# A change to a kernel

A Trainium2 kernel in raw Bass. Each change is traced through the code before it is run; then its result is given, and at the end why.

## The inputs

From the reference program:

~~~python
D_MODEL = 1024
BATCH = 1
SEQ = 512
DEPTH = 1
MIX_WIDTH = D_MODEL
MLSTM_WIDTH = MIX_WIDTH // 2
ATTN_WIDTH = MIX_WIDTH - MLSTM_WIDTH
MLSTM_HEADS = 4
MLSTM_HEAD_DIM = MLSTM_WIDTH // MLSTM_HEADS
MLSTM_QKV_BLOCK = 4
MLSTM_CONV = 5
MLSTM_CHUNK = 64
ATTN_HEAD_DIM = 64
ATTN_HEADS = ATTN_WIDTH // ATTN_HEAD_DIM
DILATED_PATTERNS = ((128, 1), (512, 4), (2048, 16))
ATTN_BLOCK = 64
REL_BUCKETS = 32
REL_MAX_DIST = 1024
N_EXPERTS = 16
EC_CAPACITY_FACTOR = 2
D_FF_EXPERT = 2 * D_MODEL
NORM_EPS = 1e-6
N_MOD = 6
PROJ_WIDTHS = (MLSTM_WIDTH, MLSTM_WIDTH, MLSTM_HEADS, MLSTM_HEADS, MLSTM_HEADS, MLSTM_HEADS,
               ATTN_WIDTH, ATTN_WIDTH, ATTN_WIDTH)
PROJ_TOTAL = sum(PROJ_WIDTHS)
DEPTH_2 = 2
N_META = 16
CHUNK = 128
PAD = (-N_META) % CHUNK
RET_HEADS = 4
RET_DK = 48
RET_DV = 96
RET_QK = RET_HEADS * RET_DK
RET_W = RET_HEADS * RET_DV
POOL_WINDOWS = (2, 4, 8, 16)
POOL_GROUP = 64
POOL_W = len(POOL_WINDOWS) * POOL_GROUP
FOX_HEADS = 6
FOX_DH = 64
def setup_inputs(seed=0):
    out = dict(first_inputs(seed))
    for name, value in second_inputs(seed + 1).items():
        if name != "x":
            out[name + "_2"] = value
    return out
def setup_inputs(seed=0):
    import zlib
    import numpy as np
    out = dict(_drawn_inputs(seed))
    spreads = {}
    factors = {'b_ada': 2.781,
     'norm1_g': 7.167,
     'conv_b': 5.921,
     'b_igate': 8.0,
     'mlstm_norm_g': 8.0,
     'mlstm_skip': 8.0,
     'q_norm_g': 8.0,
     'k_norm_g': 8.0,
     'rel_bias': 4.047,
     'norm2_g': 7.776,
     'b_router': 8.0,
     'ln_emb_g_2': 5.21,
     'ln_emb_b_2': 5.007,
     'ret_gn_g_2': 8.0,
     'ln1_g_2': 3.84,
     'ln1_b_2': 3.758,
     'ln2_g_2': 4.111,
     'ln2_b_2': 3.891}
    for name, (base, spread) in spreads.items():
        noise = np.random.default_rng([zlib.crc32(name.encode()), seed]).standard_normal(out[name].shape)
        drawn = base * np.exp(spread * noise) if base else spread * noise
        out[name] = jnp.asarray(drawn.astype(out[name].dtype))
    for name, factor in factors.items():
        out[name] = (out[name] * factor).astype(out[name].dtype)
    return out
~~~

## The kernel

This version passes the check below. Parts that the changes do not touch are left out, as marked.

~~~python
import math
from contextlib import ExitStack
import numpy as np
import concourse.bass as bass
from concourse import mybir
F32 = mybir.dt.float32
FR = mybir.dt.float32r
ALU = mybir.AluOpType
ACT = mybir.ActivationFunctionType
AX_X = mybir.AxisListType.X
P = 128
S = 512
D = 1024
KC = D // P
TT = S // P
SLOT = 4096
NSLOT = 6
MH, MD = 4, 128
GATE_AT, GATE_W = (0, 64), 104
AH, AD = 8, 64
TAPS = 5
NE, CAP, DFE = 16, 64, 2048
# ... lines 23 to 26 left out
GROUP = 37
# ... lines 28 to 30 left out
META = 16
L2 = S + META
LAYERS = 2
RH, RK, RV = 4, 48, 96
FH, FD = 6, 64
# ... lines 36 to 44 left out
class Plan:
    def __init__(self, stages, base=0):
        self.first, self.size, self.base, self.total = {}, {}, base, 0
        self.start = base
        for name, n in stages:
            assert name not in self.first
            self.first[name], self.size[name] = self.total, n
            self.total += n
    def layer(self, l):
        p = Plan([], self.base)
        p.first, p.size, p.total = self.first, self.size, self.total
        p.start = l * self.total + self.base
        return p
    def count(self, stage, i=None):
        return self.start + (self.first[stage] + (self.size[stage] if i is None else i + 1))
    def claim(self, pe, banks, freed, stage, i):
        n = self.first[stage] + i
        if self.base or n >= len(banks):
            pe.wait_ge(freed, self.start + (n + 1 - len(banks)))
        return banks[(n + (self.start if self.base else 0)) % len(banks)]
    def take(self, eng, banks, filled, stage, i):
        n = self.first[stage] + i
        eng.wait_ge(filled, self.start + (n + 1))
        return banks[(n + (self.start if self.base else 0)) % len(banks)]
def program(nc, a, out):
    with ExitStack() as ctx:
# ... lines 71 to 74 left out
        vpsum = ctx.enter_context(nc.psum_tensor("vpsum", [P, 4, 512], F32))
# ... lines 76 to 91 left out
        HR = 2 * KC * L2 + P - META
# ... lines 93 to 144 left out
        negc = share(1056, L2, rows=FH)
# ... lines 146 to 150 left out
        ident = sb("ident", [P, P])
# ... lines 152 to 195 left out
        v_filled, v_freed = sem("v_filled"), sem("v_freed")
        a_filled, a_freed = sem("a_filled"), sem("a_freed")
# ... lines 198 to 220 left out
        Q_W, K_W, V_W, XM_W, O_W = range(5)
# ... lines 222 to 229 left out
        SLOT_OF = {name: place % NSLOT for name, place, _ in LOADS}
# ... lines 231 to 316 left out
        def rows528(start, n, of=body):
# ... lines 318 to 322 left out
        H, h_hi, h_lo = rows528(0, KC), rows528(4224, KC, stream_r), rows528(0, KC, stream_r)
# ... lines 324 to 329 left out
        mixT, mix_lo, mix_hi = rows528(ML0, KC), rows528(ML0 - HR, KC, work_r), rows528(MH0 - HR, KC, work_r)
# ... lines 331 to 334 left out
        otok, sgr = tokens(T0 + 5888, RH * RV), rows528(T0 + 7808, 3)
        groups20 = body[:, T0 + 5888:T0 + 7808].rearrange("p (g v) -> p g v", v=RV)
        VF_W = FH * FD + FH
        vf, cbb = tokens(T0 + 9392, VF_W), rows528(T0 + 11342, 2)
        qf, kf = rows528(T0, 3), rows528(T0 + 1584, 3)
# ... lines 340 to 349 left out
        opart = rows528(C0, 6)
# ... lines 351 to 353 left out
        colsL = sb("colsL", [P, GROUP])
        GN, PS, LN1G, LN1B, LN2G, LN2B = 0, 3, 5, 13, 21, 29
# ... lines 356 to 362 left out
        vpair = [vpsum[:, 2 * i:2 * i + 2, :] for i in range(2)]
        apair = [apsum[:, 2 * i:2 * i + 2, :] for i in range(2)]
        def flat(b):
            return b.rearrange("p a x -> p (a x)")
        def halves(x):
            return x.rearrange("p (a x) -> p a x", a=2)
        HW = L2 // 2
        def cols(x, whole):
            return x[:, 0:S] if whole else halves(x)
# ... lines 372 to 381 stand in the diff
        def part_columns(x, k, whole):
# ... lines 383 to 396 stand in the diff
        VF = Plan([("out", 2 * TT)], base=VL.layer(LAYERS).start)
        VS = 258
        in_units = [*([("w_in_2", RK * (RH * k + h), 64, 0) for h in range(RH)] for k in range(2)),
                    [("w_in_2", 384, 192, 0), ("w_in_2", 2176, 66, 0)], [("w_in_2", 576, 192, 0), ("w_in_2", 2242, 66, 0)],
# ... lines 401 to 407 stand in the diff
        USED = in_used + [(VL, "op", 2 * i + 1) for i in range(4)]
        FFN_U, DOWN_U = [], []
        for g in range(2):
            FFN_U.append(len(UNITS))
            UNITS += [[("w_ffn1_2", P * (HALF_F * g + i), P, 0), ("w_ffn3_2", P * (HALF_F * g + i), P, 0)] for i in range(HALF_F)]
            USED += [(VL, f"fu{g}", i) for i in range(HALF_F)]
            DOWN_U.append(len(UNITS))
            UNITS += [[("w_ffn2_2", P * m, P, HALF_F * P * g)] for m in range(KC)]
            USED += [(VL, f"dn{g}", m) for m in range(KC)]
        LU = len(UNITS)
# ... lines 418 to 424 left out
        def unit_part(l, n, high, of=wring_r):
            words = unit_rows(n) * sum(cols for _, _, cols, _ in UNITS[n])
            return of[:, unit_slot(l, n), HALF2 * high:HALF2 * high + words]
        def unit_view(l, n, high, of=wring_r):
            return unit_part(l, n, high, of).rearrange("p (c n) -> p c n", c=unit_rows(n))
        loaded2 = [sem(f"loaded2_{i}") for i in range(NSLOT2)]
        const2_in, meta_in, pw_in, par_done = sem("const2_in"), sem("meta_in"), sem("pw_in"), sem("par_done")
# ... lines 432 to 434 left out
        o_rms, o_normed = sem("o_rms"), sem("o_normed")
        f_ln, pooled = sem("f_ln"), sem("pooled")
# ... lines 437 to 443 left out
        part_filled, part_freed, part_set = sem("part_filled"), sem("part_freed"), sem("part_set")
# ... lines 445 to 455 left out
        def _(sp):
# ... lines 457 to 484 left out
            def layer_unit(l, n):
                slot, at = unit_slot(l, n), 0
# ... lines 487 to 491 left out
                else:
                    before = l * LU + n - NSLOT2
                    plan, stage, i = USED[before % LU]
# ... lines 495 to 511 left out
        def _(pool):
# ... lines 513 to 529 left out
            for k in range(2):
                for q in range(2):
                    for d in range(2):
                        at = GATE_AT[k] + 32 * q + 4 * d
# ... lines 534 to 571 left out
            def output_part(h):
                i, k = h // 4, h % 2
                at, words = SLOT_OF[f"out{i}"], slice(2048 * k, 2048 * k + 2048)
# ... lines 575 to 635 left out
            for l in range(LAYERS):
                for g in range(4):
# ... lines 638 to 641 left out
                    pool.dma_start(pwL[r:r + 64, g // 2, r:r + 64],
                                   bass.AP(a["pool_w_2"].tensor, offset, [[64, 64], [1, 64]])).then_inc(pw_in, 16)
                VLl, ALl = VL.layer(l), AL.layer(l)
                pool.wait_ge(a_filled, ALl.count("ro3"))
                link(pool.memset(upad[:, :, 0:PADW], 0.0))
                pool.wait_ge(a_freed, ALl.count("u"))
                def mean(rows, c, s, last=False):
# ... lines 649 to 651 left out
                    if last:
                        minus.then_inc(pooled, 1)
# ... lines 654 to 656 left out
                link(pool.tensor_tensor(sumA[:, :, 1:W_], upad[:, :, 1:W_], upad[:, :, 0:W_ - 1], ALU.add))
                link(pool.tensor_tensor(sumB[high, 3:W_], sumA[high, 0, 3:W_], sumA[high, 0, 1:W_ - 2], ALU.add))
                mean(low, 0, sumA[:, 0, :])
                mean(high, 0, sumB)
                link(pool.tensor_tensor(sumB[:, 3:W_], sumA[:, 1, 3:W_], sumA[:, 1, 1:W_ - 2], ALU.add))
                link(pool.tensor_tensor(sumA[:, 1, 7:W_], sumB[:, 7:W_], sumB[:, 3:W_ - 4], ALU.add))
                link(pool.tensor_tensor(sumB[high, 15:W_], sumA[high, 1, 15:W_], sumA[high, 1, 7:W_ - 8], ALU.add))
# ... lines 664 to 672 stand in the diff
                    pieces = [slice(512 * j, 512 * j + 512) for j in range(4)]
                    for piece in pieces:
                        cut = pool.tensor_copy(unit_part(l, n, True)[:, piece].bitcast(FR), unit_part(l, n, False, wring)[:, piece])
                    cut.then_inc(w_high, 1)
                    pool.wait_ge(w_high, LU * l + n + 1)
# ... lines 678 to 683 stand in the diff
                    pool.dma_start(decay, a["const_decay"]).then_inc(const2_in, 16)
                    pool.dma_start(cosT, a["const_cos"]).then_inc(const2_in, 16)
                    pool.dma_start(sinT, a["const_sin"]).then_inc(const2_in, 16)
        @block.scalar
        def _(act):
# ... lines 689 to 698 left out
            def take(stage, i=0):
                return A.take(act, abank, a_filled, stage, i)
# ... lines 701 to 705 left out
            act.activation(rms1[:], take("ms1p")[:, :], ACT.Copy).then_inc(a_freed, 1)
            b = take("ms1")
            act.activation(rms1[:], b[:, :], ACT.Sqrt, bias=eps1[:, 0:1], scale=1.0 / D).then_inc(a_freed, 1)
            def input_high(i):
                at = SLOT_OF[f"in{i}"]
                act.wait_ge(loaded[at], 16 * NTH[f"in{i}"])
                if HIGH_FREE[i] is not None:
                    act.wait_ge(*HIGH_FREE[i])
                act.activation(ring_r[:, HIGH_SLOT[i], :].bitcast(FR), ring[:, at, :], ACT.Copy).then_inc(in_high, 1)
# ... lines 715 to 769 left out
            for u in range(AU + 1):
# ... lines 771 to 775 left out
                if u < AU:
                    for e in range(2):
                        act.wait_ge(v_freed, V.count(f"logits{u}", e))
                        x, at = weight[:, u % 3, e, :], 2 * (u % 2) + e
# ... lines 780 to 786 left out
            for c in range(2 * MH):
                b = take("qkm", c)
                act.activation((qm if c < MH else km)[:, c % MH, :], b[:, :], ACT.Copy,
                               scale=1.0 if c < MH else 1.0 / math.sqrt(MD)).then_inc(a_freed, 1)
# ... lines 791 to 910 left out
            for l in range(LAYERS):
                VLl, ALl = VL.layer(l), AL.layer(l)
                def take(stage, i=0):
                    return ALl.take(act, apair, a_filled, stage, i)
                def mix_high(c):
                    act.activation(mix_hi[:, c, :].bitcast(FR), mixT[:, c, :], ACT.Copy).then_inc(m_high, 1)
                weights_high(l, 3)
                for j in range(4):
                    b, freed = (take("rawq", j), a_freed) if j < 2 else (VLl.take(act, vpair, v_filled, "rawk", j - 2), v_freed)
                    act.activation(halves(raw[j // 2][:, j % 2, :]), b[:, :, 0:HW], ACT.Copy).then_inc(freed, 1)
                weights_high(l, 4)
                for t in range(5):
                    b = take("vab", t)
                    act.activation(vr[:, t, :].rearrange("p (a c) -> p a c", a=2), b[:, :, 0:192], ACT.Copy)
                    act.activation(vf[:, t, 0:132].rearrange("p (a c) -> p a c", a=2), b[:, :, 192:VS], ACT.Copy).then_inc(a_freed, 1)
                    if t == 1:
                        weights_high(l, 5)
                for t in range(5):
                    act.activation(vf[:, t, 132:VF_W], take("vc", t)[:, 0, 0:VS], ACT.Copy).then_inc(a_freed, 1)
# ... lines 930 to 937 left out
                def gate_rows(h):
                    act.activation(halves(sgr[:, h, :]), take(f"gr{h}")[:, :, 0:HW], ACT.Silu).then_inc(a_freed, 1)
                def retained_out(h):
                    b = flat(take(f"ro{h}"))
                    act.activation(otok[:, 0:TT, RV * h:RV * h + RV], b[:, 0:TT * RV].rearrange("p (t v) -> p t v", t=TT), ACT.Copy)
                    act.activation(otok[0:META, TT, RV * h:RV * h + RV], b[0:META, TT * RV:5 * RV], ACT.Copy).then_inc(a_freed, 1)
# ... lines 944 to 952 left out
                for i in range(2):
                    b = take("u", i)
                    act.activation(upad[:, i, 2 * META:2 * META + HW], b[:, 0, 0:HW], ACT.Copy)
# ... lines 956 to 985 stand in the diff
                        for e in range(2):
                            act.wait_ge(turn_filled[e], n + 1)
                            dst = fprobT[e][:, P * i:P * i + 3 * P * i + P].rearrange("p (t x) -> p t x", x=P)[:, 0::3, :] if i else \
                                fprobT[e][:, 0:P].rearrange("p (t x) -> p t x", x=P)
                            act.activation(dst, abank[e][:, 0:P * (i + 1)].rearrange("p (t x) -> p t x", x=P), ACT.Copy).then_inc(turn_freed[e], 1)
                    m = metas_before(l, u)
                    w = P if i < TT else META
                    act.wait_ge(turnM_filled, m + 1)
                    for e in range(2):
                        last = act.activation(metaT[e][0:META, P * i:P * i + w], abank[2][0:META, P * e:P * e + w], ACT.Copy)
                    last.then_inc(turnM_freed, 1)
                def heads_out(pr):
                    act.wait_ge(fo_filled, FP * l + pr + 1)
                    act.activation(mix_hi[:, 5 + pr, 0:S].bitcast(FR), abank[3][:, :], ACT.Copy).then_inc(m_high, 1)
# ... lines 1000 to 1006 stand in the diff
                    for e in range(2):
                        act.wait_ge(v_freed, VLl.count(f"fs{u}", e))
# ... lines 1009 to 1017 stand in the diff
                act.wait_ge(w_high, LU * l + OP_U + 4)
                last = l == LAYERS - 1
                warm_root(2 * l + 1)
                for c in range(KC):
                    act.wait_ge(v_freed, VLl.count("op", c))
# ... lines 1023 to 1025 left out
                norm(ALl, 0, norm_index(l, 0), colsL[:, LN1B:LN1B + KC], h_hi, last, lambda: weights_high(l, FFN_U[0] + 2))
                def hidden_high(g, n):
                    act.wait_ge(v_freed, VLl.count(f"fu{g}", n))
                    act.activation(hid_hi[:, n, 0:S if last else L2].bitcast(FR), hidden[:, n, 0:S if last else L2], ACT.Copy).then_inc(hid_high, 1)
                for g in range(2):
# ... lines 1031 to 1038 left out
                    for m in range(KC):
# ... lines 1040 to 1042 left out
                        if g == 1:
                            act.wait_ge(v_freed, VLl.count("dn1", m))
# ... lines 1045 to 1047 left out
        def _(dve):
# ... lines 1049 to 1055 left out
            def take(stage, i=0):
                return V.take(dve, vbank, v_filled, stage, i)
# ... lines 1058 to 1107 left out
            at = SLOT_OF[f"in{Q_W}"]
# ... lines 1109 to 1184 left out
            def inverse(u):
                dve.wait_ge(exp_done, 2 * u + 2)
                at = 2 * (u % 2)
# ... lines 1188 to 1201 left out
            for u in range(AU + 2):
                if 1 <= u <= AU:
                    inverse(u - 1)
                if u < AU:
# ... lines 1206 to 1208 left out
                    for e in range(2):
                        if u >= 3:
                            dve.wait_ge(turn_full[e], u - 2)
                        dve.tensor_tensor_reduce(out=weight[:, u % 3, e, :], in0=take(f"logits{u}", e)[:, :], in1=bias[:, pr % 2, e, P * qt:P * qt + S],
                                                 scale=1.0, scalar=3e38, op0=ALU.add, op1=ALU.min,
# ... lines 1214 to 1322 left out
            def select(n, e):
                def flat(x):
                    return x.rearrange("p t a c -> p t (a c)")
# ... lines 1326 to 1354 left out
            def norm(plan, k, src, gain, n, bias=None, whole=False):
# ... lines 1356 to 1358 left out
                def scale(c):
# ... lines 1360 to 1393 left out
            def weights_low(l, n):
                if l == LAYERS:
                    return
                dve.wait_ge(w_high, LU * l + n + 1)
                dve.tensor_tensor(unit_part(l, n, False).bitcast(FR), unit_part(l, n, False, wring), unit_part(l, n, True), ALU.subtract).then_inc(w_low, 1)
# ... lines 1399 to 1405 left out
            for l in range(LAYERS):
                VLl, ALl = VL.layer(l), AL.layer(l)
                def take(stage, i=0):
                    return VLl.take(dve, vpair, v_filled, stage, i)
# ... lines 1410 to 1413 left out
                def mix_low(c):
                    dve.wait_ge(m_high, MIXES * l + c + 1)
                    dve.tensor_tensor(mix_lo[:, c, :].bitcast(FR), mixT[:, c, :], mix_hi[:, c, :], ALU.subtract).then_inc(m_low, 1)
                dve.wait_ge(const2_in, 16 * (5 + 3 * l))
                for j in range(4):
# ... lines 1419 to 1424 left out
                    dve.tensor_tensor((qr, kr)[j // 2][:, j % 2, :], rtmp[:, 0, :], raw_j, ALU.add).then_inc(rot_done, 1)
                for n in range(4, 7):
                    weights_low(l, n)
                dve.wait_ge(a_freed, ALl.count("vc"))
                f_in, f_abs, f_out = (fst[:, k, :].rearrange("p (t h) -> p t h", t=5) for k in range(3))
                dve.tensor_tensor(f_in, vf[:, :, FH * FD:VF_W], bfb[:, l, :].rearrange("p (o h) -> p o h", o=1).broadcast_to([P, 5, FH]), ALU.add).then_inc(f_sum, 1)
# ... lines 1431 to 1451 left out
                dve.tensor_copy(negc, flat(take("negc"))[0:FH, 0:L2]).then_inc(v_freed, 1)
                weights_low(l, 10)
                def by_group(x):
                    return x.rearrange("p (g o) -> p g o", o=1).broadcast_to([P, 20, RV])
                dve.wait_ge(a_freed, ALl.count(f"ro{RH - 1}"))
# ... lines 1457 to 1460 left out
                dve.reduce_sum(gst[:, 1, :], squares20, AX_X).then_inc(o_var, 1)
                dve.wait_ge(o_rms, l + 1)
                link(dve.reciprocal(gst[:, 3, :], gst[:, 2, :]))
# ... lines 1464 to 1479 stand in the diff
                    f = PART_OF[u]
                    m, k = PARTS[f]
                    x = part_columns(opart[:, m - FIRST_PART, :], k, last)
                    dve.wait_ge(part_set, (KC - FIRST_PART) * l + m - FIRST_PART + 1)
                    dve.wait_ge(part_filled, len(PARTS) * l + f + 1)
                    dve.scalar_tensor_tensor(x, x, ALPHA, abank[3][:, 0:w // 2], ALU.mult, ALU.add).then_inc(part_freed, 1)
                def heads_out(pr):
                    dve.wait_ge(m_high, MIXES * l + 5 + 2 * pr + 1)
                    dve.tensor_tensor(mix_lo[:, 5 + pr, 0:S].bitcast(FR), abank[3][:, :], mix_hi[:, 5 + pr, 0:S], ALU.subtract).then_inc(fo_freed, 1)
                    dve.wait_ge(m_high, MIXES * l + 5 + 2 * pr + 2)
# ... lines 1490 to 1497 stand in the diff
                    for e in range(2):
                        b = flat(take(f"fs{u}", e))
                        dve.tensor_tensor_reduce(out=flog[0:n, u % 2, e, 0:wide], in0=b[0:n, 0:wide], in1=cbb[0:n, e, 0:wide], scale=1.0,
                                                 scalar=3e38, op0=ALU.add, op1=ALU.min,
                                                 accum_out=ast[0:n, 2 * (u % 2) + e, 0:1]).then_inc(v_freed, 1)
                    for e in range(2):
                        dve.wait_ge(fprob_done, 2 * (len(FOX) * l + u) + e + 1)
                        at = 2 * (u % 2) + e
# ... lines 1506 to 1514 stand in the diff
                    link(dve.tensor_tensor(X[:, m, 0:w], h_lo[:, m, 0:w], h_hi[:, m, 0:w], ALU.add))
                for m in range(KC):
                    if m < FIRST_PART:
                        residual(m)
                        dve.scalar_tensor_tensor(cols(X[:, m, :], last), cols(X[:, m, :], last), ALPHA, bank(take("op", m), last),
                                                 ALU.mult, ALU.add).then_inc(v_freed, 1)
                    else:
                        dve.tensor_tensor(cols(X[:, m, :], last), cols(opart[:, m - FIRST_PART, :], last), bank(take("op", m), last), ALU.add).then_inc(v_freed, 1)
                    if m in (5, 7):
                        dve.wait_ge(w_low, LU * l + OP_U + 4)
# ... lines 1525 to 1530 left out
                for g in range(2):
                    for n in range(HALF_F):
                        weights_low(l, FFN_U[g] + n + 3)
                        b = take(f"fu{g}", n)
                        dve.wait_ge(a_freed, ALl.count(f"fg{g}", n))
# ... lines 1536 to 1539 left out
                    for m in range(KC):
# ... lines 1541 to 1544 left out
                        if g == 0:
                            dve.scalar_tensor_tensor(x, x, ALPHA, bank(b, last), ALU.mult, ALU.add).then_inc(v_freed, 1)
                        else:
                            dve.tensor_tensor(x, x, bank(b, last), ALU.add).then_inc(v_freed, 1)
# ... lines 1549 to 1558 left out
        def _(pe):
            def vclaim(stage, i=0):
                return V.claim(pe, vbank, v_freed, stage, i)
            def aclaim(stage, i=0):
                return A.claim(pe, abank, a_freed, stage, i)
            def weights(name):
                pe.wait_ge(loaded[SLOT_OF[name]], 16 * NTH[name])
                return chunks(ring[:, SLOT_OF[name], :])
# ... lines 1567 to 1734 left out
            for h in range(MH):
                if h + 1 < MH:
                    memory_scores(h + 1)
                for t in range(TT):
                    for d in range(2):
# ... lines 1740 to 1745 left out
                        for jt in tiles:
                            at = (t - jt if d == 0 else t) * P
# ... lines 1748 to 1843 left out
            def up(e, j, banks):
                for r in range(4):
                    w = expert_weights(e, j + r)
                    for c in range(2):
                        for g in range(2):
                            for blk in range(2):
                                at = DFE * c + 1024 * g + 512 * blk
# ... lines 1851 to 1951 left out
            for l in range(LAYERS):
                VLl, ALl = VL.layer(l), AL.layer(l)
                def vclaim(stage, i=0):
                    return VLl.claim(pe, vpair, v_freed, stage, i)
                def aclaim(stage, i=0):
                    return ALl.claim(pe, apair, a_freed, stage, i)
                def weights(n):
                    pe.wait_ge(w_low, LU * l + n + 1)
                    return unit_view(l, n, True).bitcast(FR), unit_view(l, n, False).bitcast(FR)
                def terms(w, hi, lo):
                    return (w[0], hi), (w[0], lo), (w[1], hi)
                def project(b, w, col, hi, lo, ready=None, whole=False, of=None, opened=0):
                    chunks = w[0].shape[1]
                    for c in of or range(chunks):
                        if ready is not None:
                            ready(c)
                        for i, (w_, x) in enumerate(terms(w, hi, lo)):
                            for dst, x_ in columns(b, x[:, c, :], whole):
                                last = pe.matmul(dst, w_[:, c, col:col + P], x_.bitcast(FR),
                                                 start=c == opened and i == 0, stop=c == chunks - 1 and i == 2)
                    return last
# ... lines 1973 to 1978 left out
                def turn(b, src, i):
                    for t in range(TT):
                        pe.transpose(b[:, P * t:P * t + P], src[:, t, P * i:P * i + P], ident[:])
                    return pe.transpose(b[:, S:L2], src[0:META, TT, P * i:P * i + P], ident[0:META, 0:META])
# ... lines 1983 to 2033 left out
                def gate_sums():
# ... lines 2035 to 2038 left out
                    for t, x0, x1 in ((0, 0, P), (1, 0, P), (2, 0, P), (3, 0, P - META), (3, P - META, P)):
                        at = b[0:FH, META + P * t + x0:META + P * t + x1]
# ... lines 2041 to 2044 left out
                    pe.matmul(b[0:FH, 0:META], meta, tri1[:, 0:META], start=True, stop=True).then_inc(v_filled, 1)
                def retained(h):
                    b = flat(aclaim(f"ro{h}"))
                    pe.wait_ge(v_freed, VLl.count(f"rs{h // 2}"))
# ... lines 2049 to 2061 left out
                front, back = range(KC // 2), range(KC // 2, KC)
# ... lines 2063 to 2066 left out
                gate_rows(b, 0, back).then_inc(a_filled, 1)
# ... lines 2068 to 2072 left out
                gate_rows(b, 1, back).then_inc(a_filled, 1)
# ... lines 2074 to 2078 left out
                retained(2)
                retained(3)
                for i in range(2):
# ... lines 2082 to 2108 stand in the diff
                    b = [flat(vclaim(f"fs{u}", e)) for e in range(2)]
                    at = P * i
                    for x0, x1 in ((0, min(w, S)), (S, w)):
                        if x1 > x0:
                            for e in range(2):
                                rows = slice(64 * e, 64 * e + 64)
                                pe.matmul(b[e][0:n, x0:x1], qf[rows, pr, at:at + n], kf[rows, pr, x0:x1], start=True, stop=False)
# ... lines 2116 to 2123 left out
                def turns(u):
                    pr, i = FOX[u]
                    n, t0, m = fox_width(i)[0], turns_before(l, u), metas_before(l, u)
                    for e in range(2):
                        pe.wait_ge(fnorm_done, 2 * (len(FOX) * l + u) + e + 1)
# ... lines 2129 to 2139 left out
                def values(pr):
                    o, m = abank[3], (FU + 1) * (FP * l + pr + 1) - 1
                    if FP * l + pr >= 1:
                        pe.wait_ge(fo_freed, FP * l + pr)
                    pe.wait_ge(part_freed, parts_before(l, FU * (pr + 1) + 1))
                    pe.wait_ge(turnM_freed, m)
                    for t in range(TT):
                        for e in range(2):
                            pe.wait_ge(turn_freed[e], TT * (FP * l + pr + 1))
                            hv = slice(FD * (2 * pr + e), FD * (2 * pr + e) + FD)
                            pe.matmul(o[64 * e:64 * e + 64, P * t:S], vf[:, t, hv], fprobT[e][:, 4 * P * t:3 * P * t + S], start=t == 0, stop=False)
                    for x0, x1, dst in ((0, S, o), (S, L2, abank[2][:, 2 * P:2 * P + META])):
                        for e in range(2):
                            hv = slice(FD * (2 * pr + e), FD * (2 * pr + e) + FD)
                            last = pe.matmul(dst[64 * e:64 * e + 64, :], vf[0:META, TT, hv], metaT[e][0:META, x0:x1], start=x0 == S, stop=True)
                        last.then_inc(fo_filled if x0 == 0 else turnM_filled, 1)
# ... lines 2156 to 2162 stand in the diff
                        pe.wait_ge(part_freed, parts_before(l, u))
                    for c in range(EARLY):
                        pe.wait_ge(m_low, EARLY * l + c + 1)
                        for j, (w_, x) in enumerate(terms(w, mix_hi, mix_lo)):
                            x_ = part_columns(x[:, c, :], k, l == LAYERS - 1)
                            last = pe.matmul(abank[3][:, 0:x_.shape[1]], w_[:, c, P * (m % 2):P * (m % 2) + P], x_.bitcast(FR),
                                             start=c == 0 and j == 0, stop=c == EARLY - 1 and j == 2)
                    last.then_inc(part_filled, 1)
                end = l == LAYERS - 1
                def output(b, m, chunks):
                    return project(b, weights(OP_U + m // 2), P * (m % 2), mix_hi, mix_lo, whole=end, of=chunks, opened=0 if m < FIRST_PART else EARLY)
# ... lines 2174 to 2180 stand in the diff
                        early_part(u)
# ... lines 2182 to 2191 stand in the diff
                turns(len(FOX) - 1)
                first.append(vclaim("op", 1))
                output(first[1], 1, range(2))
                values(FP - 1)
                output(first[1], 1, range(2, EARLY))
                pe.wait_ge(fo_freed, FP * (l + 1))
                pe.wait_ge(turnM_freed, (FU + 1) * FP * (l + 1))
                for m in range(KC):
                    if m < FIRST_PART:
                        output(first[m], m, range(EARLY, KC)).then_inc(v_filled, 1)
                    else:
                        output(vclaim("op", m), m, range(EARLY, KC)).then_inc(v_filled, 1)
                    if m == 4:
                        banks = first_moments(ALl, 0, X, xsq, norm_index(l, 0), lambda c: pe.wait_ge(v_freed, VLl.count("op", c)), l == LAYERS - 1)
                last_moments(ALl, 0, banks, X, xsq, norm_index(l, 0), lambda c: pe.wait_ge(v_freed, VLl.count("op", c)), end)
# ... lines 2207 to 2210 left out
                side_by_side(outputs, h_hi, h_lo, lambda c: pe.wait_ge(h_low, KC * norm_index(l, 0) + c + 1), end)
                for g in range(2):
                    for n in range(2 if g == 0 else 0, HALF_F):
                        w = weights(FFN_U[g] + n)
                        project(aclaim(f"fg{g}", n), w, 0, h_hi, h_lo, whole=end).then_inc(a_filled, 1)
                        project(vclaim(f"fu{g}", n), w, P, h_hi, h_lo, whole=end).then_inc(v_filled, 1)
                    for m in range(KC):
                        first = (lambda c: pe.wait_ge(hid_low, FC * l + HALF_F * g + c + 1)) if m == 0 else None
                        project(vclaim(f"dn{g}", m), weights(DOWN_U[g] + m), 0, hid_hi, hid_lo, first, end).then_inc(v_filled, 1)
                        if g == 1 and m == 4:
                            banks = first_moments(ALl, 1, X, xsq, norm_index(l, 1), lambda c: pe.wait_ge(v_freed, VLl.count("dn1", c)), end)
                last_moments(ALl, 1, banks, X, xsq, norm_index(l, 1), lambda c: pe.wait_ge(v_freed, VLl.count("dn1", c)), end)
# ... lines 2223 to 2240 left out
    count = sum(((n % dil == 0) & (n // dil <= win // (2 * dil))).astype(np.int64) for win, dil in ((128, 1), (512, 4), (2048, 16)))
    table[32] = np.where(count > 0, np.log(np.maximum(count, 1)), -1e30)
    return table
def block2_tables():
# ... lines 2245 to 2258 left out
    rot = np.zeros((P, P))
# ... lines 2260 to 2281 left out
~~~

## The check

Each version is built for the chip and then run in the instruction-level simulator with its race detector on. The run must end, and the outputs must be finite and agree with the reference within bounds. A version can fail by a data race, a semaphore race, a deadlock, NaN or inf, wrong values, a read of memory that it has not written, or a refusal by the build. The simulator fills memory that was never written with NaN and refuses most reads of bytes that still belong to an earlier tile.

## Change 1, to the kernel above

~~~diff
--- before.py
+++ after.py
@@ -372,10 +372,10 @@
         def bank(b, whole):
             return b[:, 0, :] if whole else b[:, :, 0:HW]
         FP, FU, MIXES = FH // 2, 5, 5 + FH
-        FOX = [(pr, i) for pr in range(FP) for i in (TT, 0, 1, 2, 3)]
+        FOX = [(pr, i) for pr in range(FP) for i in (3, 2, 1, 0, TT)]
         EARLY, FIRST_PART = 5, 2
         PARTS = [(m, k) for m in range(FIRST_PART, KC) for k in range(2)]
-        PART_OF = {u: f for f, u in enumerate(u for u, (_, i) in enumerate(FOX) if i != 0)}
+        PART_OF = {u: f for f, u in enumerate(u for u in range(len(FOX)) if u % FU != 1)}
         assert len(PARTS) == len(PART_OF)
         def parts_before(l, u):
             return len(PARTS) * l + sum(v < u for v in PART_OF)
@@ -383,14 +383,14 @@
             return x[:, S // 2 * k:S // 2 * k + S // 2] if whole else halves(x)[:, k, :]
         def fox_v():
             for u, (pr, i) in enumerate(FOX):
-                if i == TT and pr >= 1:
+                if u % FU == 0 and pr >= 1:
                     yield f"cb{pr}", 2
                 yield f"fs{u}", 2
         VE = Plan([("meta", 1)], base=V.count("rankE"))
         def moments(k):
             return [(f"sum{k}", 1), (f"sq{k}", 1), (f"tok{k}", 1), (f"mean{k}", 1), (f"rstd{k}", 1)]
         AE = Plan(moments("E"), base=A.count("h2tok"))
-        VL = Plan([("rawk", 2), ("rot", 4)] + [(f"rs{j}", 5) for j in range(RH // 2)] + [("negc", 1), ("qf", 2), ("cb0", 2), ("qfl", 1), ("rt", 3)]
+        VL = Plan([("rawk", 2), ("rot", 4)] + [(f"rs{j}", 5) for j in range(RH // 2)] + [("negc", 1), ("rt", 3), ("qf0", 1), ("cb0", 1), ("qf1", 1), ("cb0e", 1), ("qfl", 1)]
                   + list(fox_v()) + [("op", KC)] + [st for g in range(2) for st in ((f"fu{g}", HALF_F), (f"dn{g}", KC))], base=VE.count("meta"))
         AL = Plan([("rawq", 2), ("vab", 5), ("vc", 5)] + [(st, 1) for st in ("gr0", "gr1", "ro0", "ro1", "gr2", "ro2", "ro3")]
                   + [("u", 2), ("kf", 3), ("pm", 2)] + moments(0) + [("fg0", HALF_F), ("fg1", HALF_F)] + moments(1), base=AE.count("rstdE"))
@@ -401,7 +401,7 @@
                     [("w_in_2", 2308, VS, 0)], [("w_in_2", 768, 256, 0)], [("w_in_2", 1024, 256, 0)], [("w_in_2", 1280, 128, 0), ("w_in_2", 2048, 128, 0)],
                     [("w_in_2", 1792, 256, 0)], [("w_in_2", 1408, 256, 0)], [("w_in_2", 1664, 128, 0)]]
         in_used = [(AL, "rawq", 1), (VL, "rawk", 1), (AL, "vab", 4), (AL, "vab", 4), (AL, "vc", 4), (AL, "gr1", 0), (AL, "u", 0),
-                   (AL, "kf", 0), (AL, "kf", 2), (VL, "qf", 1), (VL, "qfl", 0)]
+                   (AL, "kf", 0), (AL, "kf", 2), (VL, "qf1", 0), (VL, "qfl", 0)]
         G_U, K_U2, Q_U2, OP_U = 5, 7, 9, len(in_units)
         KEY_PAIRS = (2, 0, 1)
         UNITS = in_units + [[("w_out_2", 256 * i, 256, 0)] for i in range(4)]
@@ -664,9 +664,6 @@
                 mean(low, 1, sumA[:, 1, :])
                 mean(high, 1, sumB, last=True)
                 pool.wait_ge(pooled, l + 1)
-                for i in range(KC - FIRST_PART):
-                    m = FIRST_PART + i
-                    pool.tensor_tensor(opart[:, i, :], h_lo[:, m, :], h_hi[:, m, :], ALU.add).then_inc(part_set, 1)
                 for n in range(OP_U + 1, OP_U + 4):
                     pool.wait_ge(w_low, LU * l + n)
                     pool.wait_ge(loaded2[unit_slot(l, n)], 16 * unit_loads(l, n))
@@ -678,6 +675,10 @@
                     for piece in pieces:
                         cut = pool.tensor_tensor(unit_part(l, n, False)[:, piece].bitcast(FR), unit_part(l, n, False, wring)[:, piece], unit_part(l, n, True)[:, piece], ALU.subtract)
                     cut.then_inc(w_low, 1)
+                    if n == OP_U + 1:
+                        for i in range(KC - FIRST_PART):
+                            m = FIRST_PART + i
+                            pool.tensor_tensor(opart[:, i, :], h_lo[:, m, :], h_hi[:, m, :], ALU.add).then_inc(part_set, 1)
                 pool.wait_ge(w_low, LU * l + OP_U + 4)
                 if l < LAYERS - 1:
                     pool.wait_ge(v_freed, VLl.count("op"))
@@ -956,30 +957,38 @@
                     act.activation(upad[:, i, META:2 * META], b[:, 1, HW - META:HW], ACT.Copy)
                     act.activation(upad[:, i, 2 * META + HW:META + L2], b[:, 1, 0:HW - META], ACT.Copy).then_inc(a_freed, 1)
                 weights_high(l, 10)
+                def keys_out(n):
+                    i, b = KEY_PAIRS[n], take("kf", n)
+                    act.activation(kf[:, i, META:META + HW], b[:, 0, 0:HW], ACT.Copy)
+                    act.activation(kf[:, i, 0:META], b[:, 1, HW - META:HW], ACT.Copy)
+                    act.activation(kf[:, i, META + HW:L2], b[:, 1, 0:HW - META], ACT.Copy).then_inc(a_freed, 1)
+                def bias_copied(stage, at, e):
+                    b = VLl.take(act, vpair, v_filled, stage, at)
+                    act.activation(halves(cbb[:, e, :]), b[:, :, 0:HW], ACT.Copy).then_inc(v_freed, 1)
+                def key_bias_copied(pr):
+                    for e in range(2):
+                        bias_copied(f"cb{pr}", e, e)
+                def pool_mixed(i):
+                    act.activation(mixT[:, 3 + i, :], flat(take("pm", i))[:, 0:L2], ACT.Copy, scale=colsL[:, PS + i:PS + i + 1]).then_inc(a_freed, 1)
+                    act.wait_ge(a_freed, ALl.count("pm", i))
+                    mix_high(3 + i)
+                keys_out(0)
                 act.wait_ge(o_centered, l + 1)
                 act.activation(squares20, groups20, ACT.Square).then_inc(o_sq, 1)
                 act.wait_ge(o_var, l + 1)
                 act.activation(gst[:, 2, :], gst[:, 1, :], ACT.Sqrt, bias=eps2[:, 0:1], scale=1.0 / RV).then_inc(o_rms, 1)
-                for n, i in enumerate(KEY_PAIRS):
-                    b = take("kf", n)
-                    act.activation(kf[:, i, META:META + HW], b[:, 0, 0:HW], ACT.Copy)
-                    act.activation(kf[:, i, 0:META], b[:, 1, HW - META:HW], ACT.Copy)
-                    act.activation(kf[:, i, META + HW:L2], b[:, 1, 0:HW - META], ACT.Copy).then_inc(a_freed, 1)
-                def key_bias_copied(pr):
-                    for e in range(2):
-                        b = VLl.take(act, vpair, v_filled, f"cb{pr}", e)
-                        act.activation(halves(cbb[:, e, :]), b[:, :, 0:HW], ACT.Copy).then_inc(v_freed, 1)
-                act.wait_ge(v_freed, VLl.count("qf"))
-                key_bias_copied(0)
+                keys_out(1)
+                keys_out(2)
                 weights_high(l, OP_U)
                 for i in range(3):
                     act.wait_ge(v_freed, VLl.count("rt", i))
                     mix_high(i)
-                for i in range(2):
-                    act.activation(mixT[:, 3 + i, :], flat(take("pm", i))[:, 0:L2], ACT.Copy, scale=colsL[:, PS + i:PS + i + 1]).then_inc(a_freed, 1)
-                for i in range(2):
-                    act.wait_ge(a_freed, ALl.count("pm", i))
-                    mix_high(3 + i)
+                pool_mixed(0)
+                act.wait_ge(v_freed, VLl.count("qf0"))
+                bias_copied("cb0", 0, 0)
+                pool_mixed(1)
+                act.wait_ge(v_freed, VLl.count("qf1"))
+                bias_copied("cb0e", 0, 1)
                 def turned(u):
                     n, i = turns_before(l, u), FOX[u][1]
                     if i < TT:
@@ -1000,7 +1009,7 @@
                     act.wait_ge(turnM_filled, (FU + 1) * (FP * l + pr + 1))
                     act.activation(mix_hi[:, 5 + pr, S:L2].bitcast(FR), abank[2][:, 2 * P:2 * P + META], ACT.Copy).then_inc(m_high, 1)
                 for u, (pr, i) in enumerate(FOX):
-                    if i == TT and pr >= 1:
+                    if u % FU == 0 and pr >= 1:
                         key_bias_copied(pr)
                         turned(u - 1)
                     n, w = fox_width(i)
@@ -1009,9 +1018,9 @@
                         x = flog[0:n, u % 2, e, 0:w]
                         act.activation(x, x, ACT.Exp, bias=ast[0:n, 2 * (u % 2) + e, 0:1], scale=-1.0,
                                        accum_out=ast[0:n, 2 * (u % 2) + e, 2:3]).then_inc(fprob_done, 1)
-                    if u >= FU + 1 and i == 0:
+                    if u >= FU + 1 and u % FU == 1:
                         heads_out(pr - 1)
-                    if i != TT:
+                    if u % FU:
                         turned(u - 1)
                 turned(len(FOX) - 1)
                 heads_out(FP - 1)
@@ -1464,16 +1473,20 @@
                 dve.tensor_tensor(groups20, groups20, by_group(gst[:, 3, :]), ALU.mult).then_inc(o_normed, 1)
                 def query(i, stage, at):
                     dve.tensor_scalar(halves(qf[:, i, :]), take(stage, at)[:, :, 0:HW], -1.0 / math.sqrt(FD), None, ALU.mult).then_inc(v_freed, 1)
-                query(0, "qf", 0)
-                query(1, "qf", 1)
-                weights_low(l, OP_U)
-                dve.wait_ge(v_freed, VLl.count("cb0"))
-                query(2, "qfl", 0)
                 for i in range(3):
                     dve.scalar_tensor_tensor(mixT[:, i, :], flat(take("rt", i))[:, 0:L2], colsL[:, GN + i:GN + i + 1], sgr[:, i, :],
                                              ALU.mult, ALU.mult).then_inc(v_freed, 1)
-                for c in range(EARLY):
-                    mix_low(c)
+                weights_low(l, OP_U)
+                mix_low(0)
+                mix_low(1)
+                query(0, "qf0", 0)
+                mix_low(2)
+                mix_low(3)
+                dve.wait_ge(v_freed, VLl.count("cb0"))
+                query(1, "qf1", 0)
+                mix_low(4)
+                dve.wait_ge(v_freed, VLl.count("cb0e"))
+                query(2, "qfl", 0)
                 last = l == LAYERS - 1
                 w = S if last else L2
                 def part_out(u):
@@ -1490,8 +1503,8 @@
                     dve.tensor_tensor(mix_lo[:, 5 + pr, S:L2].bitcast(FR), abank[2][:, 2 * P:2 * P + META], mix_hi[:, 5 + pr, S:L2], ALU.subtract).then_inc(turnM_freed, 1)
                 for u, (pr, i) in enumerate(FOX):
                     n, wide = fox_width(i)
-                    dve.wait_ge(v_freed, VLl.count(f"cb{pr}"))
-                    if i == TT:
+                    dve.wait_ge(v_freed, VLl.count(f"cb{pr}" if pr else "cb0e"))
+                    if u % FU == 0:
                         part_out(u)
                     if u >= 2:
                         dve.wait_ge(turnM_filled, metas_before(l, u - 2) + 1)
@@ -1506,9 +1519,9 @@
                         link(dve.reciprocal(ast[0:n, at, 3:4], ast[0:n, at, 2:3]))
                         x = flog[0:n, u % 2, e, 0:wide]
                         dve.tensor_scalar(x, x, ast[0:n, at, 3:4], None, ALU.mult).then_inc(fnorm_done, 1)
-                    if 1 <= i < TT:
+                    if u % FU >= 2:
                         part_out(u)
-                    if u >= FU + 1 and i == 0:
+                    if u >= FU + 1 and u % FU == 1:
                         heads_out(pr - 1)
                 heads_out(FP - 1)
                 def residual(m):
@@ -2082,27 +2095,36 @@
                     project(aclaim("u", i), weights(G_U + 1 + i), P * (1 - i), h_hi, h_lo).then_inc(a_filled, 1)
                 for n, i in enumerate(KEY_PAIRS):
                     project(aclaim("kf", n), weights(K_U2 + (n + 1) // 2), P * ((n + 1) % 2), h_hi, h_lo).then_inc(a_filled, 1)
+                def bias_row(stage, at, pr, e):
+                    b = vclaim(stage, at)
+                    for k in range(2):
+                        last = pe.matmul(b[:, k, 0:HW], ident[0:FH, 2 * pr + e:2 * pr + e + 1].broadcast_to([FH, P]), halves(negc)[:, k, :], start=True, stop=True)
+                    last.then_inc(v_filled, 1)
                 def key_bias(pr):
                     for e in range(2):
-                        b = vclaim(f"cb{pr}", e)
-                        for k in range(2):
-                            last = pe.matmul(b[:, k, 0:HW], ident[0:FH, 2 * pr + e:2 * pr + e + 1].broadcast_to([FH, P]), halves(negc)[:, k, :], start=True, stop=True)
-                        last.then_inc(v_filled, 1)
-                for i in range(2):
-                    project(vclaim("qf", i), weights(Q_U2), P * i, h_hi, h_lo).then_inc(v_filled, 1)
-                pe.wait_ge(v_freed, VLl.count("negc"))
-                key_bias(0)
-                project(vclaim("qfl"), weights(Q_U2 + 1), 0, h_hi, h_lo).then_inc(v_filled, 1)
-                for i in range(3):
-                    b = flat(vclaim("rt", i))
-                    pe.wait_ge(o_normed, l + 1)
-                    turn(b, otok, i).then_inc(v_filled, 1)
-                for i in range(2):
+                        bias_row(f"cb{pr}", e, pr, e)
+                def pool_mix(i):
                     b = flat(aclaim("pm", i))
-                    pe.wait_ge(pooled, l + 1)
-                    pe.wait_ge(pw_in, 64 * (l + 1))
+                    if i == 0:
+                        pe.wait_ge(pooled, l + 1)
+                        pe.wait_ge(pw_in, 64 * (l + 1))
                     pe.matmul(b[:, 0:S], pwL[:, i, :], sumA[:, i, 2 * META:META + L2], start=True, stop=True)
                     pe.matmul(b[:, S:L2], pwL[:, i, :], sumA[:, i, META:2 * META], start=True, stop=True).then_inc(a_filled, 1)
+                pe.wait_ge(o_normed, l + 1)
+                for i in range(3):
+                    turn(flat(vclaim("rt", i)), otok, i).then_inc(v_filled, 1)
+                project(vclaim("qf0"), weights(Q_U2), 0, h_hi, h_lo).then_inc(v_filled, 1)
+                pool_mix(0)
+                b = vclaim("qf1")
+                project(b, weights(Q_U2), P, h_hi, h_lo, of=front)
+                pe.wait_ge(v_freed, VLl.count("negc"))
+                bias_row("cb0", 0, 0, 0)
+                project(b, weights(Q_U2), P, h_hi, h_lo, of=back).then_inc(v_filled, 1)
+                pool_mix(1)
+                b = vclaim("qfl")
+                project(b, weights(Q_U2 + 1), 0, h_hi, h_lo, of=front)
+                bias_row("cb0e", 0, 0, 1)
+                project(b, weights(Q_U2 + 1), 0, h_hi, h_lo, of=back).then_inc(v_filled, 1)
                 def scores(u):
                     pr, i = FOX[u]
                     n, w = fox_width(i)
@@ -2156,7 +2178,7 @@
                 def early_part(u):
                     pr, i = FOX[u]
                     m, k = PARTS[PART_OF[u]]
-                    drained, w = FP * l + pr - (i == TT and pr >= 1), weights(OP_U + m // 2)
+                    drained, w = FP * l + pr - (u % FU == 0 and pr >= 1), weights(OP_U + m // 2)
                     if drained >= 1:
                         pe.wait_ge(fo_freed, drained)
                     if parts_before(l, u) >= 1:
@@ -2174,7 +2196,7 @@
                 pe.wait_ge(a_freed, ALl.count("pm"))
                 pe.wait_ge(mask_done, 2)
                 for u, (pr, i) in enumerate(FOX):
-                    if i == TT:
+                    if u % FU == 0:
                         if pr >= 1:
                             key_bias(pr)
                             turns(u - 1)
@@ -2182,10 +2204,10 @@
                         scores(u)
                     else:
                         scores(u)
-                        if u >= FU + 1 and i == 0:
+                        if u >= FU + 1 and u % FU == 1:
                             values(pr - 1)
                         turns(u - 1)
-                        if i >= 1:
+                        if u % FU >= 2:
                             early_part(u)
                 first = [vclaim("op", 0)]
                 output(first[0], 0, range(EARLY))
~~~

### Trace

1. Hunks in order.
 - FOX becomes (3,2,1,0,TT) per pair; PART_OF, fox_v and the loop tests move from tile numbers to `u % FU`.
 - VL: `negc, qf(2), cb0(2), qfl, rt(3)` becomes `negc, rt(3), qf0, cb0, qf1, cb0e, qfl`.
 - in_used: unit 9 is now released by `qf1`.
 - Pool: the six opart adds move behind unit OP_U+1.
 - ACT: keys_out(0) moves ahead of the `o_centered` wait; bias copies and pm copies interleave.
 - DVE: rt goes first, then mix_low mixed with queries.
 - PE: o_normed wait and rt turns first, then qf0, pm0, qf1 around cb0, pm1, qfl around cb0e.

2. Plan size. Old part: 1+2+2+1+3 = 9. New part: 1+3+1+1+1+1+1 = 9. `total` and the layer parity of the two vpair slots do not change.

3. Do v_filled increments follow plan order? Let qf0 have index a, cb0 a+1, qf1 a+2, cb0e a+3, qfl a+4. PE claims qf1 first and runs chunks 0-3, then `bias_row("cb0", 0, 0, 0)` increments, then the back half increments for qf1. Order of increments: a, a+1, a+2. The qfl/cb0e pair gives a+3, a+4. The order matches.

4. Does an open accumulation lose its bits? qf1 sits in slot a mod 2 and cb0 in the other, so their two-bank groups are distinct. The `start=True` of bias_row clears only its own banks. `start=c == opened and i == 0` is true only at chunk 0 in front; back runs from 4 to 7 and stops at 7. The groups are whole.

5. Claims. qf1 waits for freed a+1 (qf0), cb0 for a (rt2), cb0e for a+2 (cb0), qfl for a+3 (qf1). Each is the previous user of the same slot.

6. v_freed has two writers, ACT and DVE. DVE frees rt0-2 and qf0. ACT waits `VLl.count("qf0")` and frees cb0. DVE waits `count("cb0")` and frees qf1. ACT waits `count("qf1")` and frees cb0e. DVE waits `count("cb0e")` and frees qfl. The chain is total, so a count cannot be met by the wrong increment.

7. Is there a cycle among the four engines?
 - PE fills kf0, kf1; kf2 reuses kf0's slot, which keeps_out(0), properly keys_out(0), frees before ACT waits on o_centered.
 - PE then waits o_normed. DVE needs o_sq and o_rms from ACT; neither needs rt, and kf1 comes after o_rms in ACT. No cycle.
 - DVE does rt0-2; rt2's claim needs rt0 freed, already done in DVE order.
 - `weights_low(l, OP_U)` needs w_high for unit 11, which ACT issues after keys_out(2).
 - mix_low(0), (1) need mix_high(0), (1), after rt. query(0) frees qf0. mix_low(3) needs pool_mixed(0); PE issues pm0 before qf1. mix_low(4) needs pm1, issued after qf1's back half and before qfl. ACT reaches it after cb0. Every wait points backwards.

8. Could unit 11's load wait for qf, now that DVE needs it before query(0)? The load waits for unit 11 - NSLOT2. NSLOT2's line is left out, but `weights_high(l, 3)` stands before ACT takes rawq, whose fill releases unit 0, so four units are likely resident together. With four slots unit 11 waits for unit 7, `kf` 0. Units 12, 13 and 14 would wait for kf2, qf1 and qfl, which do not depend on the Pool cuts. With four slots the question closes.

9. Pool. Unit 12 waits w_low LU*l+12, given by DVE's moved weights_low(OP_U). After its cut come six opart adds. part_out(0) waits part_set 1, and early_part(0) waits w_low 13 through `weights`; both are met without unit 13. All six part_set values are waited for by the part_outs before the op stage writes X. The delayed reads stay ordered.

10. Scores. fs0,0 has index a+5 and its claim waits freed a+4; fs0,1 waits a+5, which is qfl. Both claims precede the matmuls, so all three qf rows are written. kf is ordered by `pe.wait_ge(a_freed, ALl.count("pm"))`. DVE reads cbb after `cb0e`, hence both e rows.

11. fprobT order. Tile i writes blocks i+3t for t = 0..i; i=3 spans ten blocks, four picked (3, 6, 9, 12). values reads 4t to 3t+3, so writing order within the pair is irrelevant. metaT for TT is now last; values(0) waits turnM_freed 5, which is all five turns, and turn_freed 4.

12. Does pair 1's first tile, now i=3, overwrite fprobT still read by values(0)? At u=6 PE does scores(6), values(0), turns(5). turned(5) waits turn_filled from turns(5), and TensorE matmuls complete in program order by the Trainium skill's TensorE page. The overwrite comes after the reads. At u=14 only meta remains, and values(2) waits turnM_freed 17.

13. Parts. u % 5 != 1 gives u = 0,2,3,4,5,7,8,9,10,12,13,14: twelve, equal to PARTS. These are the old positions. values(0) waits parts_before(l,6) = 5, and part_out(5) stands before fs5 on DVE.

14. turns_before and metas_before are left out. They are called with u; the printed lines do not show whether they assume TT first, so nothing is concluded against them.

15. keys_out(0) writes kf row 2, T0+2640 to T0+3168, before squares20 is written. The place of squares20 is left out. A 1920-word buffer at T0 would end at T0+1920, short of row 2; elsewhere it is not visible. Rows 0 and 1 are still written after o_var, and qf after the variance chain.

16. mixT, mix_lo and mix_hi rows are now written while PE still reads h_hi/h_lo for the queries. Those h rows are read later still by opart and residual, so they cannot share bytes with mix. negc is also read later, by pairs 1 and 2.

17. No fault follows from the printed lines. The riskiest access is the early kf row 2 write; its fill is ordered by `take("kf", n)`, though its neighbours in memory are unprinted. The reordered v_freed chain is closed by `dve.wait_ge(v_freed, VLl.count("cb0e"))`. The forecast is a pass.

Verdict before the run: it passes the check (chance of passing: 82 in 100).

### Result

The version passed the check. It also gave the right result on a Trainium2 chip.

## Why change 1 passed

A near version failed with a data race:

~~~text
PsumBankConflict: PSUM bank conflict (core 0): DVE READ(vpsum) and the earlier PE WRITE(vpsum) both use PSUM bank 0, partitions 0-31, and nothing orders them: the earlier instruction is PE instruction #5205 and engine DVE is only synchronized with PE instructions through #5200.
Prior Instruction I-8792 :  PE Matmult out=[dt.float32@vpsum_set:[[2048, 128], [1, 264]]] in=[dt.float32r@stream_r_set+6336:[[8560, 128], [1, 264]], dt.float32r@wring_r_set+9408:[[16512, 128], [1, 128]]] start_tensor_calc=False stop_tensor_calc=False tile_size=(128, 128) tile_position=(0, 0) 
[cut]
~~~

From that version to this one (the hunks that bear on the fault; one other is left out):

~~~diff
--- before.py
+++ after.py
@@ -391,5 +391,5 @@
             return [(f"sum{k}", 1), (f"sq{k}", 1), (f"tok{k}", 1), (f"mean{k}", 1), (f"rstd{k}", 1)]
         AE = Plan(moments("E"), base=A.count("h2tok"))
-        VL = Plan([("rawk", 2), ("rot", 4)] + [(f"rs{j}", 5) for j in range(RH // 2)] + [("negc", 1), ("rt", 3), ("qf", 2), ("cb0", 1), ("qfl", 1), ("cb0e", 1)]
+        VL = Plan([("rawk", 2), ("rot", 4)] + [(f"rs{j}", 5) for j in range(RH // 2)] + [("negc", 1), ("rt", 3), ("qf0", 1), ("cb0", 1), ("qf1", 1), ("cb0e", 1), ("qfl", 1)]
                   + list(fox_v()) + [("op", KC)] + [st for g in range(2) for st in ((f"fu{g}", HALF_F), (f"dn{g}", KC))], base=VE.count("meta"))
         AL = Plan([("rawq", 2), ("vab", 5), ("vc", 5)] + [(st, 1) for st in ("gr0", "gr1", "ro0", "ro1", "gr2", "ro2", "ro3")]
@@ -985,8 +985,8 @@
                     mix_high(i)
                 pool_mixed(0)
-                act.wait_ge(v_freed, VLl.count("qf"))
+                act.wait_ge(v_freed, VLl.count("qf0"))
                 bias_copied("cb0", 0, 0)
                 pool_mixed(1)
-                act.wait_ge(v_freed, VLl.count("qfl"))
+                act.wait_ge(v_freed, VLl.count("qf1"))
                 bias_copied("cb0e", 0, 1)
                 def turned(u):
@@ -1480,10 +1480,11 @@
                 mix_low(0)
                 mix_low(1)
-                query(0, "qf", 0)
+                query(0, "qf0", 0)
                 mix_low(2)
-                query(1, "qf", 1)
                 mix_low(3)
+                dve.wait_ge(v_freed, VLl.count("cb0"))
+                query(1, "qf1", 0)
                 mix_low(4)
-                dve.wait_ge(v_freed, VLl.count("cb0"))
+                dve.wait_ge(v_freed, VLl.count("cb0e"))
                 query(2, "qfl", 0)
                 last = l == LAYERS - 1
@@ -2113,7 +2114,7 @@
                 for i in range(3):
                     turn(flat(vclaim("rt", i)), otok, i).then_inc(v_filled, 1)
-                project(vclaim("qf", 0), weights(Q_U2), 0, h_hi, h_lo).then_inc(v_filled, 1)
+                project(vclaim("qf0"), weights(Q_U2), 0, h_hi, h_lo).then_inc(v_filled, 1)
                 pool_mix(0)
-                b = vclaim("qf", 1)
+                b = vclaim("qf1")
                 project(b, weights(Q_U2), P, h_hi, h_lo, of=front)
                 pe.wait_ge(v_freed, VLl.count("negc"))
~~~

The place most likely to break is the nesting on PE. `bias_row("cb0", 0, 0, 0)` ends with its own `v_filled` increment while `qf1` is half projected, with its `back` chunks still to come. The rule comes from the code: `take` waits for `self.start + (n + 1)`, a bare count, so plan order must equal increment order. Here it does: the plan lists `("cb0", 1), ("qf1", 1), ("cb0e", 1), ("qfl", 1)`.

The near version listed `("qf", 2), ("cb0", 1)` but issued the same nested code. The increment of cb0 therefore filled the count that `query(1, "qf", 1)` waits for, and DVE could read an unfinished accumulation. The message fits. The PE write has `stop_tensor_calc=False`, and its moving operand at 6336 is 4224 + 4·528, row 4 of `h_hi`, the first chunk of `back`. DVE is synchronized only through #5200, while the write is #5205. The message does not name the DVE instruction; `query(1, "qf", 1)` is the likely one. The `qfl`/`cb0e` pair had the same inversion; a failure there is not run.

In this version the reordered DVE waits, `cb0` before `query(1, "qf1", 0)` and `cb0e` before `query(2, "qfl", 0)`, also keep the `v_freed` increments of the two engines in plan order.

The trace in hindsight. The forecast was right. Step 3 decided it, with steps 5 and 6 for the claims and the two writers of `v_freed`. Recounted: nine plan entries before and after, twelve parts, `parts_before` 5 at u = 6, `turnM_freed` 5 and 17, kf row 2 from T0+2640 to T0+3168. Step 8 inferred the ring's depth and step 16 the separation of the mix rows, both partly on left-out lines. Step 14 left `turns_before` and `metas_before` open, and step 15 the place of squares20. The simulator pass shows that none of these broke the check, and the chip run gave the right result.

To carry over. When one PSUM group is issued inside another and readers wait on a shared running count, compare the order of the final increments with the plan's order, and do the same for the freeing counts when two engines raise them.
